# A change to a kernel

A Trainium2 kernel in Tile. Each change is traced through the code before it is run; then its result is given, and at the end why.

## The inputs

From the reference program:

~~~python
D_MODEL = 1024
BATCH = 1
SEQ = 1024
DEPTH = 1
MIX_WIDTH = D_MODEL
MLA_WIDTH = MIX_WIDTH // 2
RET_WIDTH = MIX_WIDTH - MLA_WIDTH
MLA_HEADS = 4
MLA_NOPE_DIM = 128
MLA_ROPE_DIM = 64
MLA_QK_DIM = MLA_NOPE_DIM + MLA_ROPE_DIM
MLA_V_DIM = MLA_WIDTH // MLA_HEADS
MLA_Q_RANK = 256
MLA_KV_RANK = 128
Q_BLOCK = 128
RET_HEADS = 4
RET_HEAD_DIM = RET_WIDTH // RET_HEADS
RET_CHUNK = 128
MEM_TOKENS = 256
CROSS_HEADS = 4
CROSS_HEAD_DIM = D_MODEL // CROSS_HEADS
N_GROUPS = 4
EXPERTS_PER_GROUP = 8
N_EXPERTS = N_GROUPS * EXPERTS_PER_GROUP
TOP_K = 2
EXPERT_FF = 256
ROPE_BASE = 10000.0
EPS = 1e-6
NEG_INF = -1e30
IN_SPLITS = (MLA_Q_RANK, MLA_KV_RANK, MLA_ROPE_DIM, RET_WIDTH, RET_WIDTH, RET_WIDTH, RET_WIDTH)
IN_COLS = sum(IN_SPLITS)
kernel_name = 'hybrid_mla_retention_hmoe_block'
~~~

The reference program's inputs, by name, type and shape:

~~~text
x: float32 [1, 1024, 1024]
mem: float32 [1, 256, 1024]
positions: int32 [1, 1024]
attn_norm_g: float32 [1, 1024]
w_in: float32 [1, 1024, 2496]
mla_q_norm_g: float32 [1, 256]
mla_w_uq: float32 [1, 256, 768]
mla_kv_norm_g: float32 [1, 128]
mla_w_ukv: float32 [1, 128, 1024]
mla_q_qk_g: float32 [1, 192]
mla_k_qk_g: float32 [1, 192]
ret_gn_g: float32 [1, 512]
w_out: float32 [1, 1024, 1024]
cross_norm_g: float32 [1, 1024]
mem_norm_g: float32 [1, 1024]
cross_w_q: float32 [1, 1024, 1024]
cross_w_kv: float32 [1, 1024, 2048]
cross_q_qk_g: float32 [1, 256]
cross_k_qk_g: float32 [1, 256]
cross_w_o: float32 [1, 1024, 1024]
moe_norm_g: float32 [1, 1024]
router_w_group: float32 [1, 1024, 4]
router_b_group: float32 [1, 4]
router_w_expert: float32 [1, 1024, 32]
router_b_expert: float32 [1, 32]
expert_w_gate: float32 [1, 32, 1024, 256]
expert_w_up: float32 [1, 32, 1024, 256]
expert_w_down: float32 [1, 32, 256, 1024]
~~~

## The kernel

This version passes the check below. Parts that the changes do not touch are left out, as marked.

~~~python
import math
from contextlib import ExitStack
import numpy as np
import concourse.bass as bass
import concourse.tile as tile
from concourse import mybir
from concourse._compat import with_exitstack
import concourse._compat as _compat
def _quiet(msg, *args, **kwargs):
    pass
_compat.warn_once_per_call_stack = _quiet
_compat.log.warn_once_per_call_stack = _quiet
# ... lines 13 to 21 left out
OP = mybir.AluOpType
AX = mybir.AxisListType
PSUM = bass.MemoryType.PSUM
DRAM = bass.MemoryType.DRAM
S = 1024
D = 1024
NT = 8
EPS = 1e-6
NE = 32
FF = 256
CAP = 128
OUT_ROWS = S + 128
# ... lines 34 to 43 stand in the diff
C1 = 6.28125
# ... lines 45 to 48 left out
def shape_constants():
    lg = np.log(1.0 - 2.0 ** (-5.0 - np.arange(NH)))
    t = np.arange(S, dtype=np.float64) + 1.0
# ... lines 52 to 62 left out
    c["slot"][:, 128] = S + j
# ... lines 64 to 66 left out
    f = np.float32(10000.0) ** (-np.arange(half, dtype=np.float32) / np.float32(half))
# ... lines 68 to 70 left out
_CONST_NAMES = ["ident", "tri", "neg", "dec", "freq", "tok", "slot", "pick"]
# ... lines 72 to 88 stand in the diff
        mm(out, sH, mL, start=False, stop=False)
        mm(out, sL, mH, start=False, stop=stop)
    def split(self, H, L, src, scale=None):
        nc = self.nc
        if scale is None:
            nc.scalar.activation(H, src, AF.Copy)
            nc.vector.tensor_tensor(L, src, H.bitcast(F32), OP.subtract)
        else:
            nc.scalar.activation(H, src, AF.Copy, scale=scale)
# ... lines 98 to 105 left out
    def wpiece(self, srcs, n, gains, name):
        raw = self.wtile().rearrange("p (k n) -> p k n", k=2)
        H = self.W.tile([128, 2, 512], F32R, name="wh", tag="wh", bufs=WB)
        L = self.W.tile([128, 2, 512], F32R, name="wl", tag="wl", bufs=WB)
# ... lines 110 to 133 left out
    def constants(self):
        nc, a, sm = self.nc, self.a, self.sm
        self.ident = sm.tile([128, 128], F32, name="ident", bufs=1)
        nc.sync.dma_start(self.ident, a["c_ident"])
        self.mhalf = sm.tile([128, 1], F32, name="mhalf", bufs=1)
        nc.gpsimd.memset(self.mhalf, -0.5)
        warm = sm.tile([128, 1], F32, name="warm", bufs=1)
        nc.gpsimd.tensor_tensor(warm, self.mhalf, self.mhalf, OP.mult)
        nc.gpsimd.tensor_tensor(warm, warm, self.mhalf, OP.pow)
        self.gain = {}
        self.load_gain("attn_norm_g", 8)
    def late_constants(self):
# ... lines 146 to 152 stand in the diff
        self.identb = sm.tile([128, 128], BF, name="identb", bufs=1)
        nc.vector.tensor_copy(self.identb, self.ident)
        self.dec = sm.tile([128, NT, 2, NH], F32, name="dec", bufs=1)
# ... lines 156 to 163 left out
    def pos_tables(self):
        nc, a, sm = self.nc, self.a, self.sm
        pi = sm.tile([128, NT], I32, name="posi", bufs=1)
        nc.sync.dma_start(pi, a["positions"][0].rearrange("(t p) -> p t", p=128))
        pf = sm.tile([128, NT], F32, name="posf", bufs=1)
# ... lines 169 to 186 stand in the diff
            nc.vector.scalar_tensor_tensor(fl(red), fl(n), -C3, fl(red), OP.mult, OP.add)
# ... lines 188 to 194 stand in the diff
    def mla_tables(self):
        nc, sm = self.nc, self.sm
        self.rt = {}
        gg = []
        for name in ("mla_q_qk_g", "mla_k_qk_g"):
            g = self.a[name][0]
            gb = self.small([128, 64], "gb")
            nc.sync.dma_start(gb, g[128:192].partition_broadcast(128))
# ... lines 203 to 210 stand in the diff
                nc.vector.tensor_tensor(Sn[:, :, s], self.sin[s][:, :, ::2], bc(1 - s), OP.mult)
# ... lines 212 to 234 stand in the diff
            self.nc.scalar.activation(t[:, :m * 128], tr[:, :m * 128], AF.Copy)
        return [t[:, i * 128:(i + 1) * 128] for i in range(m)]
    def square(self, acc, src, scale=1.0):
        n = 1
        for k in src.shape[1:]:
# ... lines 240 to 242 left out
        self.nc.scalar.activation(j, src, AF.Square, accum_out=acc, scale=scale)
# ... lines 244 to 247 left out
    def wtile(self, name="raw"):
        return self.W.tile([128, 1024], F32, name=name, tag="raw", bufs=3)
    def phase_a(self):
        nc, a, sm = self.nc, self.a, self.sm
        x = a["x"][0]
        self.ss1 = sm.tile([128, NT], F32, name="ss1", bufs=1)
        self.ssx = sm.tile([128, NT, 2], F32, name="ssx", bufs=1)
        self.r1 = sm.tile([128, NT], F32, name="r1", bufs=1)
        self.xT = []
        w_in = a["w_in"][0]
        wc = None
        for tb in range(NT):
            xt = self.wtile("xin")
# ... lines 261 to 267 stand in the diff
                t0 = {1: 0, 3: 2, 7: 4}[tb]
                nc.vector.tensor_tensor(self.ss1[:, t0:tb + 1], self.ssx[:, t0:tb + 1, 0], self.ssx[:, t0:tb + 1, 1],
                                        OP.add)
                self.inv_rms(self.r1[:, t0:tb + 1], self.ss1[:, t0:tb + 1], D, "r1")
# ... lines 272 to 280 stand in the diff
            nc.sync.dma_start(self.cd[tb * 128:(tb + 1) * 128, :], c)
            if "c" in self.dbg:
                nc.sync.dma_start(self.dbg["c"][tb * 128:(tb + 1) * 128, :], c)
    def phase_b(self):
        nc, a, sm = self.nc, self.a, self.sm
# ... lines 286 to 288 left out
        vs = sm.tile([128, NT, NH], F32, name="vs", bufs=1)
        nc.vector.tensor_tensor(vs, self.dec[:, :, 0, :], r2[:, :, None].to_broadcast([128, NT, NH]), OP.mult)
        os = sm.tile([128, NT, NH], F32, name="os", bufs=1)
        nc.vector.tensor_tensor(os, self.dec[:, :, 1, :], self.r1[:, :, None].to_broadcast([128, NT, NH]), OP.mult)
        rh = sm.tile([128, NT], F32, name="rh", bufs=1)
        nc.vector.tensor_scalar(rh, self.r1, 0.5, None, OP.mult)
# ... lines 295 to 313 stand in the diff
                t1 = wk[:, :256].rearrange("p (q s c) -> p q s c", q=2, s=2)
                nc.vector.tensor_tensor(t1, y, self.cos[:, tb, None, None, :].to_broadcast([128, 2, 2, 64]), OP.mult)
                qk = wk[:, 256:].rearrange("p (q s c) -> p q s c", q=2, s=2)
                for s in range(2):
                    nc.vector.tensor_tensor(qk[:, :, s], y[:, :, 1 - s],
# ... lines 319 to 329 stand in the diff
                o = sc[:, 128:256]
# ... lines 331 to 333 left out
                if tb < NT - 1:
                    nc.tensor.matmul(state[:, :128], qkf[:, 128:], v, start=(tb == 0), stop=(tb == NT - 2),
                                     skip_group_check=True)
                    ssb = self.small([128, 128], "ssb")
                    nc.scalar.activation(ssb, state[:, :128], AF.Copy)
# ... lines 339 to 357 left out
    def rope_mla(self, out, y, tb, name, heads):
        nc = self.nc
        C, Sn = self.rt[name]
# ... lines 361 to 366 left out
    def phase_c(self):
        nc, a, sm = self.nc, self.a, self.sm
# ... lines 369 to 372 left out
        wukv = self.wpiece([wkv[:, i * 512:(i + 1) * 512] for i in range(2)], 512, [gkv, gkv], "ukv")
# ... lines 374 to 405 stand in the diff
                    self.square(st[:, 2 * i + h:2 * i + h + 1], p[:, h])
                q = self.slot([128, 3, 128], name="qn")
# ... lines 408 to 443 stand in the diff
                rows = slice(64 * hh, 64 * hh + 64)
# ... lines 445 to 451 stand in the diff
                             g < ng - 1)
                    if g == ng - 1:
                        nc.tensor.matmul(s[:, k1 - k0 - 128:k1 - k0], self.identb, self.negb, start=False, stop=True)
                    nc.vector.tensor_reduce(mx[:, g:g + 1], sn, axis=AX.X, op=OP.max)
                    sc.append((sn, k0, k1))
# ... lines 457 to 459 left out
                nc.vector.scalar_tensor_tensor(nb, mx[:, 0:1], -1.0, fq[:, h:h + 1], OP.mult, OP.mult)
# ... lines 461 to 467 stand in the diff
                if ng == 2:
# ... lines 469 to 471 left out
                PT = []
# ... lines 473 to 479 stand in the diff
            oa = self.slot([128, NH, 128], name="oa")
            nc.scalar.activation(oa, po.rearrange("p (h c) -> p h c", h=NH), AF.Copy)
            for dst in [self.mad] + ([self.dbg["mixa"]] if "mixa" in self.dbg else []):
                nc.sync.dma_start(dst.rearrange("(h v) t -> v h t", h=NH)[:, :, tk], oa)
    def phase_d(self):
        nc, a, sm = self.nc, self.a, self.sm
        x = a["x"][0]
        go = sm.tile([128, 8], F32, name="go", bufs=1)
        nc.vector.memset(go[:, :4], 1.0)
        nc.sync.dma_start(go[:, 4:8], a["ret_gn_g"][0].rearrange("(k p) -> p k", p=128))
        self.sx1 = sm.tile([128, NT, 2], F32, name="sx1", bufs=1)
        w = a["w_out"][0]
        oT = [None] * NT
        self.x1T = [[] for _ in range(NT)]
        for c in range(2):
            cols = slice(c * 512, (c + 1) * 512)
            wc = self.wchunk(lambda k: w[k * 128:(k + 1) * 128, cols], 512, go)
            for tb in range(NT):
                rows = slice(tb * 128, (tb + 1) * 128)
                if c == 0:
                    ma = self.slot([128, NH, 128], name="ma")
# ... lines 501 to 516 stand in the diff
        t = self.small([128, NT], "t8")
        nc.vector.tensor_tensor(t, self.sx1[:, :, 0], self.sx1[:, :, 1], OP.add)
        self.inv_rms(self.rx1, t, D, "rx1")
    def phase_e0(self):
        nc, a, sm = self.nc, self.a, self.sm
# ... lines 522 to 528 left out
        mT = []
        for m in range(2):
            mt = self.wtile("mem")
            nc.sync.dma_start(mt, a["mem"][0][m * 128:(m + 1) * 128, :])
            sq = self.small([128, 4], "sqm")
            for i in range(2):
                self.square(sq[:, i:i + 1], mt[:, i * 512:(i + 1) * 512])
# ... lines 536 to 552 stand in the diff
                ph = p.rearrange("p (h c) -> p h c", h=2)
                st = self.small([128, 2], "stk")
                for h in range(2):
                    self.square(st[:, h:h + 1], ph[:, h])
                f = self.small([128, 2], "fk")
# ... lines 558 to 564 stand in the diff
                    ms = slice(m * 128, (m + 1) * 128)
                    self.split(self.cK[h][0][:, d, ms], self.cK[h][1][:, d, ms], tr[:, i * 128:(i + 1) * 128],
                               ggc[:, d:d + 1])
    def phase_e(self):
        nc, a, sm = self.nc, self.a, self.sm
        w = a["cross_w_q"][0]
        for c in range(2):
# ... lines 572 to 578 stand in the diff
                st = self.small([128, 2], "stq")
                for h in range(2):
                    self.square(st[:, h:h + 1], q[:, h * 256:(h + 1) * 256])
# ... lines 582 to 589 stand in the diff
                        self.mm3(s[:, h * 256:(h + 1) * 256], qT[2 * h + d][0], qT[2 * h + d][1], K[0][:, d], K[1][:, d],
                                 d == 0, d == 1)
                mx = self.small([128, 2], "cmx")
                nc.vector.tensor_reduce(mx, s.rearrange("p (h c) -> p h c", h=2), axis=AX.X, op=OP.max)
# ... lines 594 to 596 left out
                P = self.slot([128, 512], name="cP")
                for h in range(2):
                    hs = slice(h * 256, (h + 1) * 256)
                    nc.scalar.activation(P[:, hs], s[:, hs], AF.Exp, bias=nb[:, h:h + 1], scale=f[:, h:h + 1],
                                         accum_out=su[:, h:h + 1])
                rc = self.small([128, 2], "crc")
                nc.vector.reciprocal(rc, su)
# ... lines 604 to 611 stand in the diff
                    for m in range(2):
                        nc.tensor.matmul(po[:, i * 128:(i + 1) * 128], self.cV[m][c][:, vs], PT[2 * h + m],
                                         start=(m == 0), stop=(m == 1))
                oc = self.slot([128, 512], name="oc")
                nc.scalar.activation(oc, po, AF.Copy)
                for dst in [self.ocd] + ([self.dbg["oc"]] if "oc" in self.dbg else []):
                    nc.sync.dma_start(dst[c * 512:(c + 1) * 512, tb * 128:(tb + 1) * 128].rearrange(
                        "(k p) t -> p k t", p=128), oc.rearrange("p (k t) -> p k t", k=4))
    def phase_f(self):
        nc, a, sm = self.nc, self.a, self.sm
# ... lines 622 to 628 left out
        oT = [None] * NT
        x2 = [None] * NT
        s2 = sm.tile([128, NT, 3], F32, name="s2", bufs=1)
        r2 = sm.tile([128, NT], F32, name="rx2", bufs=1)
        for c in range(2):
            cols = slice(c * 512, (c + 1) * 512)
            wc = self.wchunk(lambda k: w[k * 128:(k + 1) * 128, cols], 512, None)
            for tb in range(NT):
                rows = slice(tb * 128, (tb + 1) * 128)
# ... lines 638 to 651 stand in the diff
                if c == 0:
                    continue
                nc.sync.dma_start(self.out[rows, :], x2[tb])
                if "x2" in self.dbg:
# ... lines 656 to 662 stand in the diff
                                                   r2[:, tb:tb + 1], gb.rearrange("t (p k) -> t k p", k=8)[:, ks],
# ... lines 664 to 674 stand in the diff
                                         stop=(i + k == 4))
                nc.vector.tensor_copy(self.logits[:, tb], pl[:, :36])
        self.dump("logits", self.logits.rearrange("p t n -> p (t n)"))
    def route(self):
        nc, a, M = self.nc, self.a, self.M
        t = lambda n, name: M.tile([128, NT, n], F32, name=name, tag="g_" + name, bufs=1)
        bc = lambda ap, n: ap[:, None, :].to_broadcast([128, NT, n])
        col = lambda ap, n: ap.to_broadcast([128, NT, n])
# ... lines 683 to 690 left out
        slot = M.tile([128, 129], F32, name="slot", bufs=1)
# ... lines 692 to 742 left out
        for i in range(2):
            V.tensor_tensor(pw[i], pw[i], one, OP.mult)
            ohe = B[i][:, :, 2].rearrange("p t (g e) -> p t g e", g=4)
            V.tensor_tensor(ohe, ohg[:, :, :, None].to_broadcast([128, NT, 4, 8]),
                            oh[i][:, :, None, :].to_broadcast([128, NT, 4, 8]), OP.mult)
            V.tensor_tensor(B[i][:, :, 0], B[i][:, :, 2], tok[:, :, None].to_broadcast([128, NT, NE]), OP.mult)
            V.tensor_tensor(B[i][:, :, 1], B[i][:, :, 2], col(pw[i], NE), OP.mult)
        self.dump("B0", B[0].rearrange("p t s e -> p (t s e)"))
        self.dump("B1", B[1].rearrange("p t s e -> p (t s e)"))
        ind = M.tile([128, NT, NE], BF, name="ind", bufs=1)
        V.tensor_tensor(ind, B[0][:, :, 2], B[1][:, :, 2], OP.add)
        trib = M.tile([128, 128], BF, name="trib", bufs=1)
# ... lines 755 to 766 stand in the diff
        V.tensor_reduce(cnt, pc[:, :NE], axis=AX.X, op=OP.max)
# ... lines 768 to 771 left out
        wr = t(NE, "wr")
        place = [M.tile([128, NT], F32, name="place%d" % i, bufs=1) for i in range(2)]
        for i in range(2):
            V.tensor_tensor(wr, pr.rearrange("p (t e) -> p t e", t=NT), B[i][:, :, 2], OP.mult)
            V.tensor_reduce(place[i], wr, axis=AX.X, op=OP.add)
# ... lines 777 to 779 left out
        if "idx" in self.dbg:
            f = M.tile([128, NE], F32, name="idxf", bufs=1)
            V.tensor_copy(f, self.idx)
# ... lines 783 to 789 stand in the diff
                nc.vector.tensor_scalar(A, self.slotrow, self.place[i][:, t:t + 1], None, OP.is_equal)
                nc.tensor.matmul(pl, A, self.B[i][:, t].rearrange("p s e -> p (s e)"), start=(t + i == 0),
                                 stop=(t + i == NT))
        gate = M.tile([128, NE], F32, name="gate", tag="gate", bufs=2)
        nc.vector.tensor_copy(gate, pl[:, NE:2 * NE])
        ix = M.tile([128, NE], F32, name="ixf", tag="ixf", bufs=2)
        nc.vector.tensor_scalar(ix, pl[:, 2 * NE:], -1.0, 1.0, OP.mult, OP.add)
        idx = M.tile([128, NE], I32, name="idx", tag="idx", bufs=2)
        nc.vector.scalar_tensor_tensor(idx, ix, self.slotcol, pl[:, :NE], OP.mult, OP.add)
        return idx, gate
    def overflow(self):
        tc, nc, a, M = self.tc, self.nc, self.a, self.M
        wg, wu, wd = a["expert_w_gate"][0], a["expert_w_up"][0], a["expert_w_down"][0]
        n = nc.values_load(self.nch[0:1, 0:1], min_val=1, max_val=NCHUNK)
        with tc.For_i(1, n):
# ... lines 805 to 809 left out
            with tc.For_i(0, NE) as e:
# ... lines 811 to 815 left out
                nc.gpsimd.indirect_dma_start(out=xg[:CAP], out_offset=None, in_=self.hmd,
                                             in_offset=bass.IndirectOffsetOnAxis(ap=ic[:CAP, :1], axis=0),
                                             bounds_check=S - 1, oob_is_err=False)
                raw = [M.tile([128, 8 * FF], F32, name="raw", tag="raw", bufs=RAWB) for _ in range(3)]
                nc.sync.dma_start(raw[0], wg[bass.ds(e, 1)].rearrange("o (p k) n -> p (o k n)", k=8))
                nc.sync.dma_start(raw[1], wu[bass.ds(e, 1)].rearrange("o (p k) n -> p (o k n)", k=8))
# ... lines 822 to 843 stand in the diff
                    nc.scalar.activation(y[:, i * 512:(i + 1) * 512], py, AF.Copy)
                nc.gpsimd.indirect_dma_start(out=self.out, out_offset=bass.IndirectOffsetOnAxis(ap=ic[:CAP, :1], axis=0),
                                             in_=y[:CAP], in_offset=None, compute_op=OP.add)
    def expert_act(self, p, gate):
        nc, M = self.nc, self.M
# ... lines 849 to 851 left out
        pj = lambda ap: ap.rearrange("t (p j) -> t j p", j=2)
        nc.vector.scalar_tensor_tensor(act, pj(sl), gate, pj(p[:, FF:]), OP.mult, OP.mult)
        return act.rearrange("t j p -> t (j p)")
    def moe(self):
        nc, a, M = self.nc, self.a, self.M
# ... lines 857 to 864 left out
        for e in range(NE):
# ... lines 866 to 869 left out
            raw = [M.tile([128, 8 * FF], F32, name="raw", tag="raw", bufs=RAWB) for _ in range(3)]
# ... lines 871 to 873 left out
            W = []
            for j in range(4):
                H = M.tile([128, 2, 2, FF], F32R, name="H", tag="H", bufs=HB)
                L = M.tile([128, 2, 2, FF], F32R, name="L", tag="L", bufs=HB)
                for i in range(2):
                    self.split(H[:, :, i], L[:, :, i],
                               raw[i].rearrange("p (k n) -> p k n", k=8)[:, 2 * j:2 * j + 2])
                W += [(H[:, k].rearrange("p s n -> p (s n)"), L[:, k].rearrange("p s n -> p (s n)")) for k in range(2)]
            Wd = []
            for j in range(2):
                H = M.tile([128, D], F32R, name="H", tag="H", bufs=HB)
                L = M.tile([128, D], F32R, name="L", tag="L", bufs=HB)
                self.split(H, L, raw[2][:, j * D:(j + 1) * D])
# ... lines 887 to 902 stand in the diff
            self.split(aH, aL, tr[:, :FF])
# ... lines 904 to 910 stand in the diff
# ... lines 911 to 913 left out
    def run(self):
        tc = self.tc
# ... lines 916 to 922 stand in the diff
            self.cd = dr.tile([S, 448], F32, name="cd")
            self.mrd = dr.tile([S, 512], F32, name="mrd")
            self.mad = dr.tile([512, S], F32, name="mad")
# ... lines 926 to 953 stand in the diff
# ... lines 954 to 976 left out
~~~

## The check

Each version is built for the chip and then run in the instruction-level simulator with its race detector on. The run must end, and the outputs must be finite and agree with the reference within bounds. A version can fail by a data race, a semaphore race, a deadlock, NaN or inf, wrong values, a read of memory that it has not written, or a refusal by the build. The simulator fills memory that was never written with NaN and refuses most reads of bytes that still belong to an earlier tile. Tile gives a tile its slot at its first write; tiles of one tag take their slots in the order in which the code first writes them, while other ready work may be reordered; a deadlock over slots is found when the kernel is built. The race detector takes semaphore waits and drains, with what follows from them, as order. Queue order serves between TensorE's matmuls and transposes, except in the row-tile case below; on another engine it does not order a compute instruction's write after an earlier compute instruction's read, whatever the distance. It also counts as data races, when nothing orders them, two engines on one PSUM bank and 32-partition quadrant, reads included; two matmuls from different row tiles of one tiling mode into one bank and quadrant; and two Pool instructions in which different Q7 cores both read or both write the same 16 partitions, the cores being counted from each operand's start partition. A wait on an engine's compute instruction covers its earlier compute instructions. Most reads of SBUF or PSUM bytes last written under another tensor's name are refused, padding included.

## Change 1, to the kernel above

~~~diff
--- before.py
+++ after.py
@@ -34,10 +34,6 @@
 NCHUNK = -(-S // CAP)
 NH = 4
 WB = 4
-TS = 42
-MMB = 5
-SMB = 1
-TRB = 2
 RAWB = 8
 HB = 8
 TWO_PI = 2.0 * math.pi
@@ -72,17 +68,17 @@
 class Layer:
     def __init__(self, tc, a, out, dbg=None, stop=None):
         self.tc, self.nc, self.a, self.out, self.dbg, self.stop = tc, tc.nc, a, out, dbg or {}, stop
-    def slot(self, shape, dtype=F32, name="t"):
-        return self.T.tile(shape, dtype, name=name, tag="T")
+    def slot(self, shape, dtype=F32, name="t", bufs=2):
+        return self.P.tile(shape, dtype, name=name, tag=name, bufs=bufs)
     def small(self, shape, name, dtype=F32, bufs=2):
         return self.sm.tile(shape, dtype, name=name, tag=name, bufs=bufs)
-    def mmbank(self, n=512, name="mm"):
-        t = self.ps.tile([128, 512], F32, name=name, tag="mm", bufs=MMB)
+    def bank(self, role, n=512):
+        t = self.ps.tile([128, 512], F32, name="ps_" + role, tag=role, bufs=self.banks[role])
         return t[:, :n]
-    def trbank(self, name="tr"):
-        return self.ps.tile([128, 512], F32, name=name, tag="tr", bufs=TRB)
-    def smbank(self, name="smp"):
-        return self.ps.tile([128, 512], F32, name=name, tag="sm", bufs=SMB)
+    def psum(self, **banks):
+        assert sum(banks.values()) <= 8
+        self.banks = banks
+        return self.tc.tile_pool(name="ps_" + "_".join(banks), bufs=1, space=PSUM, reuse_waits="tile")
     def mm3(self, out, sH, sL, mH, mL, start, stop):
         mm = self.nc.tensor.matmul
         mm(out, sH, mH, start=start, stop=False)
@@ -146,7 +142,7 @@
         nc, a, sm = self.nc, self.a, self.sm
         self.tri = sm.tile([128, 128], F32, name="tri", bufs=1)
         nc.sync.dma_start(self.tri, a["c_tri"])
-        negf = self.slot([128, 128], name="negf")
+        negf = self.slot([128, 128], name="negf", bufs=1)
         nc.sync.dma_start(negf, a["c_neg"])
         self.negb = sm.tile([128, 128], BF, name="negb", bufs=1)
         nc.vector.tensor_copy(self.negb, negf)
@@ -169,18 +165,18 @@
         nc.vector.tensor_copy(pf, pi)
         fr = sm.tile([128, 64], F32, name="freq", bufs=1)
         nc.sync.dma_start(fr, a["c_freq"])
-        ang = self.slot([128, NT, 64], name="ang")
+        ang = self.slot([128, NT, 64], name="ang", bufs=1)
         for t in range(NT):
             nc.vector.tensor_scalar(ang[:, t], fr, pf[:, t:t + 1], None, OP.mult)
-        self.cos = self.slot([128, NT, 64], name="cos")
-        sn = self.slot([128, NT, 64], name="sn")
+        self.cos = self.slot([128, NT, 64], name="cos", bufs=1)
+        sn = self.slot([128, NT, 64], name="sn", bufs=1)
         for dst, sh in ((self.cos, math.pi / 2), (sn, 0.0)):
-            n = self.slot([128, NT, 64], name="n")
+            n = self.slot([128, NT, 64], name="n", bufs=1)
             nc.vector.tensor_scalar(n, ang, 1.0 / TWO_PI, MAGIC + sh / TWO_PI if sh == 0.0 else 0.25, OP.mult, OP.add)
             if sh:
                 nc.vector.tensor_scalar(n, n, MAGIC, None, OP.add)
             nc.vector.tensor_scalar(n, n, MAGIC, None, OP.subtract)
-            red = self.slot([128, NT, 64], name="red")
+            red = self.slot([128, NT, 64], name="red", bufs=1)
             fl = lambda x: x.rearrange("p t c -> p (t c)")
             nc.vector.scalar_tensor_tensor(fl(red), fl(n), -C1, fl(ang), OP.mult, OP.add)
             nc.vector.scalar_tensor_tensor(fl(red), fl(n), -C2, fl(red), OP.mult, OP.add)
@@ -188,7 +184,7 @@
             nc.vector.tensor_scalar(red, red, sh, PI_IN, OP.add, OP.min)
             nc.vector.tensor_scalar(red, red, -PI_IN, None, OP.max)
             nc.scalar.activation(dst, red, AF.Sin)
-        ms = self.slot([128, NT, 64], name="ms")
+        ms = self.slot([128, NT, 64], name="ms", bufs=1)
         nc.vector.tensor_scalar(ms, sn, -1.0, None, OP.mult)
         self.sin = [ms, sn]
         self.mla_tables()
@@ -203,8 +199,8 @@
             gn = self.small([128, 1], "gn")
             nc.sync.dma_start(gn, g[0:128][:, None])
             gg.append(gn)
-            C = self.slot([128, NT, 2, 32], name="C" + name)
-            Sn = self.slot([128, NT, 2, 32], name="S" + name)
+            C = self.tab.tile([128, NT, 2, 32], F32, name="C" + name, bufs=1)
+            Sn = self.tab.tile([128, NT, 2, 32], F32, name="S" + name, bufs=1)
             for s in range(2):
                 bc = lambda i: gb[:, None, i * 32:(i + 1) * 32].to_broadcast([128, NT, 32])
                 nc.vector.tensor_tensor(C[:, :, s], self.cos[:, :, ::2], bc(s), OP.mult)
@@ -212,23 +208,23 @@
             self.rt[name] = (C, Sn)
         self.ggn = sm.tile([128, 1], F32, name="ggn", bufs=1)
         nc.vector.tensor_tensor(self.ggn, gg[0], gg[1], OP.mult)
-    def split_T(self, src, m, pool):
-        H = pool.tile([128, 512], F32R, name="TH", tag="T")
-        L = pool.tile([128, 512], F32R, name="TL", tag="T")
+    def split_T(self, src, m, name, bufs):
+        H = self.slot([128, 512], F32R, name + "H", bufs)
+        L = self.slot([128, 512], F32R, name + "L", bufs)
         self.split(H[:, :m * 128], L[:, :m * 128], src)
         return [(H[:, i * 128:(i + 1) * 128], L[:, i * 128:(i + 1) * 128]) for i in range(m)]
-    def to_T(self, src, nblk, pool):
+    def to_T(self, src, nblk, name, bufs, role="tr"):
         xt = []
         for b in range(0, nblk, 4):
             m = min(4, nblk - b)
-            tr = self.trbank()
+            tr = self.bank(role)
             self.transposes(tr, src[:, b * 128:(b + m) * 128], m)
-            xt += self.split_T(tr[:, :m * 128], m, pool)
+            xt += self.split_T(tr[:, :m * 128], m, name, bufs)
         return xt
-    def to_T1(self, src, m, vector=False):
-        tr = self.trbank()
+    def to_T1(self, src, m, name, bufs, vector=False, role="tr"):
+        tr = self.bank(role)
         self.transposes(tr, src, m)
-        t = self.slot([128, 512], name="TF")
+        t = self.slot([128, 512], F32, name, bufs)
         if vector:
             self.nc.vector.tensor_copy(t[:, :m * 128], tr[:, :m * 128])
         else:
@@ -261,7 +257,7 @@
             nc.sync.dma_start(xt, x[tb * 128:(tb + 1) * 128, :])
             for i in range(2):
                 self.square(self.ssx[:, tb, i:i + 1], xt[:, i * 512:(i + 1) * 512])
-            self.xT.append(self.to_T(xt, 8, self.X))
+            self.xT.append(self.to_T(xt, 8, "xT", 2 * NT))
             if tb == 0:
                 wc = self.wchunk(lambda k: w_in[k * 128:(k + 1) * 128, 0:448], 448, self.gain["attn_norm_g"])
             if tb in (1, 3, 7):
@@ -272,9 +268,9 @@
         self.late_constants()
         self.css = sm.tile([128, NT, 4], F32, name="css", bufs=1)
         for tb in range(NT):
-            p = self.mmbank(448)
+            p = self.bank("pj", 448)
             self.project(p, self.xT[tb], wc)
-            c = self.slot([128, 448], name="c")
+            c = self.slot([128, 448], name="c", bufs=3)
             nc.scalar.activation(c, p, AF.Copy, scale=self.r1[:, tb:tb + 1])
             for i, (o, n) in enumerate(((0, 256), (256, 128), (384, 64))):
                 self.square(self.css[:, tb, i:i + 1], c[:, o:o + n])
@@ -295,19 +291,19 @@
         for h in range(NH):
             wc = self.wchunk(lambda k: w_in[k * 128:(k + 1) * 128, 448:2496].rearrange(
                 "p (g c) -> p g c", g=4)[:, :, h * 128:(h + 1) * 128], 512, self.gain["attn_norm_g"])
-            state = self.ps.tile([128, 512], F32, name="state", tag="sm", bufs=SMB)
+            state = self.bank("st")
             mv = self.small([128, NT, 2], "mv")
-            sg = [self.slot([128, 4, 128], name="sg") for _ in range(2)]
-            mixr = [self.slot([128, 4, 128], name="mixr") for _ in range(2)]
+            sg = [self.slot([128, 4, 128], name="sg", bufs=4) for _ in range(2)]
+            mixr = [self.slot([128, 4, 128], name="mixr", bufs=4) for _ in range(2)]
             ssb = None
             for tb in range(NT):
-                p = self.mmbank()
+                p = self.bank("pj")
                 self.project(p, self.xT[tb], wc)
                 tg = self.small([128, 128], "tg")
                 nc.scalar.activation(tg, p[:, 384:512], AF.Tanh, scale=rh[:, tb:tb + 1])
                 nc.vector.scalar_tensor_tensor(sg[tb // 4][:, tb % 4], tg, 1.0, p[:, 384:512], OP.add, OP.mult)
-                wk = self.slot([128, 512], name="wk")
-                w2 = self.slot([128, 512], name="w2")
+                wk = self.slot([128, 512], name="wk", bufs=3)
+                w2 = self.slot([128, 512], name="w2", bufs=3)
                 v = w2[:, 256:384]
                 nc.scalar.activation(v, p[:, 256:384], AF.Copy, scale=vs[:, tb, h:h + 1])
                 y = p[:, :256].rearrange("p (q s c) -> p q s c", q=2, s=2)
@@ -319,11 +315,11 @@
                                             self.sin[s][:, tb, None, :].to_broadcast([128, 2, 64]), OP.mult)
                 qkf = wk[:, 256:]
                 nc.vector.tensor_tensor(qkf, qkf, wk[:, :256], OP.add)
-                tr = self.trbank()
+                tr = self.bank("tr")
                 self.transposes(tr, qkf, 2)
                 qkT = w2[:, :256]
                 nc.scalar.activation(qkT, tr[:, :256], AF.Copy)
-                sc = self.trbank()
+                sc = self.bank("sc")
                 nc.tensor.matmul(sc[:, :128], qkT[:, 128:], qkT[:, :128], start=True, stop=True)
                 sT = w2[:, 384:]
                 nc.vector.tensor_tensor(sT, sc[:, :128], self.tri, OP.mult)
@@ -374,32 +370,32 @@
         cs = sm.tile([128, NT, 2], F32, name="cs", bufs=1)
         for i, n in enumerate((256, 128)):
             self.inv_rms(cs[:, :, i], self.css[:, :, i], n, "cs")
-        KN = [self.X.tile([128, NH, S], F32R, name="KN%d" % i, tag="KN%d" % i, bufs=1) for i in range(2)]
-        KR = [self.X.tile([128, 2, S], F32R, name="KR%d" % i, tag="KR%d" % i, bufs=1) for i in range(2)]
+        KN = [self.slot([128, NH, S], F32R, "KN%d" % i, 1) for i in range(2)]
+        KR = [self.slot([128, 2, S], F32R, "KR%d" % i, 1) for i in range(2)]
         V = []
         for tb in range(NT):
             tk = slice(tb * 128, (tb + 1) * 128)
-            c = self.slot([128, 448], name="c")
+            c = self.slot([128, 448], name="c", bufs=3)
             nc.sync.dma_start(c, self.cd[tk, :])
             nc.vector.tensor_scalar(c[:, :256], c[:, :256], cs[:, tb, 0:1], None, OP.mult)
             nc.vector.tensor_scalar(c[:, 256:384], c[:, 256:384], cs[:, tb, 1:2], None, OP.mult)
-            cT = self.to_T(c, 3, self.T)
+            cT = self.to_T(c, 3, "cT", 2, "trp")
             st = self.small([128, 8], "st8")
-            pk = []
-            vn = self.X.tile([128, NH, 128], F32, name="vn", tag="T")
+            kn = self.slot([128, NH, 128], name="kn")
+            vn = self.slot([128, NH, 128], F32, "vn", NT)
             for i in range(2):
-                p = self.mmbank()
+                p = self.bank("pj")
                 self.mm3(p, cT[2][0], cT[2][1], wukv[i][0], wukv[i][1], True, True)
                 p = p.rearrange("p (h s c) -> p h s c", h=2, s=2)
                 for h in range(2):
                     self.square(st[:, 4 + 2 * i + h:5 + 2 * i + h], p[:, h, 0])
                 nc.scalar.activation(vn[:, 2 * i:2 * i + 2], p[:, :, 1], AF.Copy)
-                pk.append(p)
+                nc.scalar.activation(kn[:, 2 * i:2 * i + 2], p[:, :, 0], AF.Copy)
             V.append(vn)
             nc.vector.tensor_tensor(st[:, 4:8], st[:, 4:8], self.css[:, tb, 2:3].to_broadcast([128, 4]), OP.add)
             qT = []
             for i in range(2):
-                p = self.mmbank(384)
+                p = self.bank("pj", 384)
                 self.project(p, cT[:2], wuq[i])
                 p = p.rearrange("p (h c) -> p h c", h=2)
                 for h in range(2):
@@ -408,36 +404,34 @@
                 nc.scalar.activation(q[:, :2], p[:, :, :128], AF.Copy)
                 self.rope_mla(q[:, 2].rearrange("p (h s c) -> p h s c", h=2, s=2),
                               p[:, :, 128:].rearrange("p h (s c) -> p h s c", s=2), tb, "mla_q_qk_g", 2)
-                tr = self.trbank()
+                tr = self.bank("trp")
                 self.transposes(tr, q.rearrange("p k c -> p (k c)"), 3)
-                H = self.slot([128, 3, 128], F32R, name="qTH")
-                L = self.slot([128, 3, 128], F32R, name="qTL")
+                H = self.slot([128, 3, 128], F32R, name="qTH", bufs=4)
+                L = self.slot([128, 3, 128], F32R, name="qTL", bufs=4)
                 self.split(H, L, tr[:, :384].rearrange("p (k c) -> p k c", k=3))
                 qT.append((H, L))
             f = self.small([128, 8], "f8")
             self.inv_rms(f, st, 192, "f8")
             fq = self.small([128, 4], "fq")
             nc.vector.tensor_scalar(fq, f[:, :4], 192 ** -0.5, None, OP.mult)
-            kn = self.slot([128, NH, 128], name="kn")
-            for i in range(2):
-                nc.vector.tensor_tensor(kn[:, 2 * i:2 * i + 2], pk[i][:, :, 0],
-                                        f[:, 4 + 2 * i:6 + 2 * i, None].to_broadcast([128, 2, 128]), OP.mult)
+            for h in range(NH):
+                nc.vector.tensor_scalar(kn[:, h], kn[:, h], f[:, 4 + h:5 + h], None, OP.mult)
             krt = self.slot([128, 512], name="krt")
             kr1 = krt[:, 256:320].rearrange("p (h s c) -> p h s c", h=1, s=2)
             self.rope_mla(kr1, c[:, None, 384:448].rearrange("p h (s c) -> p h s c", s=2), tb, "mla_k_qk_g", 1)
             kr = krt[:, :256].rearrange("p (h c) -> p h c", h=NH)
             nc.vector.tensor_tensor(kr, kr1.rearrange("p h s c -> p h (s c)").to_broadcast([128, NH, 64]),
                                     f[:, 4:8, None].to_broadcast([128, NH, 64]), OP.mult)
-            tr = self.trbank()
+            tr = self.bank("trp")
             self.transposes(tr, kn.rearrange("p k c -> p (k c)"), 4)
             self.split(KN[0][:, :, tk], KN[1][:, :, tk], tr.rearrange("p (k c) -> p k c", k=4), self.ggn)
-            tr = self.trbank()
+            tr = self.bank("trp")
             self.transposes(tr, kr.rearrange("p k c -> p (k c)"), 2)
             self.split(KR[0][:, :, tk], KR[1][:, :, tk], tr[:, :256].rearrange("p (k c) -> p k c", k=2))
             nk = tb + 1
             groups = {5: [(0, 384), (384, 640)]}.get(nk) or [(k, min(k + 512, nk * 128)) for k in range(0, nk * 128, 512)]
             ng = len(groups)
-            po = self.smbank("po")
+            po = self.bank("po")
             for h in range(NH):
                 i, hh = divmod(h, 2)
                 qH, qL = qT[i]
@@ -445,7 +439,7 @@
                 mx = self.small([128, 4], "mx")
                 sc = []
                 for g, (k0, k1) in enumerate(groups):
-                    s = self.mmbank()
+                    s = self.bank("sc")
                     sn = s[:, :k1 - k0]
                     self.mm3(sn, qH[:, hh], qL[:, hh], KN[0][:, h, k0:k1], KN[1][:, h, k0:k1], True, False)
                     self.mm3(sn, qH[rows, 2], qL[rows, 2], KR[0][rows, i, k0:k1], KR[1][rows, i, k0:k1], False,
@@ -461,7 +455,7 @@
                 su = self.small([128, 2], "su")
                 P = []
                 for g, (sn, k0, k1) in enumerate(sc):
-                    pt = self.slot([128, 512], name="P")
+                    pt = self.slot([128, 512], name="P", bufs=6)
                     nc.scalar.activation(pt[:, :k1 - k0], sn, AF.Exp, bias=nb, scale=fq[:, h:h + 1],
                                          accum_out=su[:, g:g + 1])
                     P.append(pt)
@@ -473,7 +467,7 @@
                 for g, (sn, k0, k1) in enumerate(sc):
                     n = k1 - k0
                     nc.vector.tensor_scalar(P[g][:, :n], P[g][:, :n], rc, None, OP.mult)
-                    PT += self.to_T1(P[g], n // 128)
+                    PT += self.to_T1(P[g], n // 128, "PT", 6)
                 for kb in range(nk):
                     nc.tensor.matmul(po[:, h * 128:(h + 1) * 128], V[kb][:, h], PT[kb], start=(kb == 0),
                                      stop=(kb == nk - 1))
@@ -501,16 +495,18 @@
                     nc.sync.dma_start(ma, self.mad.rearrange("(h v) t -> v h t", h=NH)[:, :, rows])
                     mr = self.slot([128, 512], name="mr")
                     nc.sync.dma_start(mr, self.mrd[rows, :])
-                    oT[tb] = self.split_T(ma.rearrange("p h c -> p (h c)"), 4, self.T)
-                    oT[tb] += self.to_T(mr, 4, self.T)
-                xr = self.slot([128, 512], name="xr")
+                    oT[tb] = self.split_T(ma.rearrange("p h c -> p (h c)"), 4, "oT", 2 * NT)
+                    oT[tb] += self.to_T(mr, 4, "oT", 2 * NT)
+                xr = self.slot([128, 512], name="xr", bufs=4)
                 nc.sync.dma_start(xr, x[rows, cols])
-                p = self.mmbank()
+                p = self.bank("pj")
                 self.project(p, oT[tb], wc)
                 nc.vector.tensor_tensor(xr, p, xr, OP.add)
                 nc.sync.dma_start(self.x1d[rows, cols], xr)
                 self.square(self.sx1[:, tb, c:c + 1], xr)
-                self.x1T[tb] += self.to_T(xr, 4, self.X)
+                P, self.P = self.P, self.X
+                self.x1T[tb] += self.to_T(xr, 4, "x1T", 2 * NT)
+                self.P = P
                 if "x1" in self.dbg:
                     nc.sync.dma_start(self.dbg["x1"][rows, cols], xr)
         self.rx1 = sm.tile([128, NT], F32, name="rx1", bufs=1)
@@ -536,17 +532,17 @@
             nc.vector.tensor_tensor(sq[:, 2:3], sq[:, 0:1], sq[:, 1:2], OP.add)
             self.inv_rms(sq[:, 3:4], sq[:, 2:3], D, "rm")
             nc.vector.tensor_scalar(mt, mt, sq[:, 3:4], None, OP.mult)
-            mT.append(self.to_T(mt, 8, self.T))
+            mT.append(self.to_T(mt, 8, "mT", 4))
         w = a["cross_w_kv"][0]
-        self.cK = [[self.slot([128, 2, 256], F32R, name="cK") for _ in range(2)] for _ in range(NH)]
+        self.cK = [[self.slot([128, 2, 256], F32R, "cK", 8) for _ in range(2)] for _ in range(NH)]
         self.cV = [[None, None] for _ in range(2)]
         for c in range(4):
             wc = self.wchunk(lambda k: w[k * 128:(k + 1) * 128, c * 512:(c + 1) * 512], 512, self.gain["mem_norm_g"])
             for m in range(2):
-                p = self.mmbank()
+                p = self.bank("pj")
                 self.project(p, mT[m], wc)
                 if c >= 2:
-                    v = self.slot([128, 512], name="cVn")
+                    v = self.slot([128, 512], F32, "cVn", 4)
                     nc.scalar.activation(v, p, AF.Copy)
                     self.cV[m][c - 2] = v
                     continue
@@ -558,7 +554,7 @@
                 self.inv_rms(f, st, 256, "fk")
                 kn = self.slot([128, 2, 256], name="ckn")
                 nc.vector.tensor_tensor(kn, ph, f[:, :, None].to_broadcast([128, 2, 256]), OP.mult)
-                tr = self.trbank()
+                tr = self.bank("tr")
                 self.transposes(tr, kn.rearrange("p h c -> p (h c)"), 4)
                 for i in range(4):
                     h, d = 2 * c + i // 2, i % 2
@@ -572,7 +568,7 @@
             wc = self.wchunk(lambda k: w[k * 128:(k + 1) * 128, c * 512:(c + 1) * 512], 512, self.gain["cross_norm_g"])
             for tb in range(NT):
                 r = self.rx1[:, tb:tb + 1]
-                p = self.mmbank()
+                p = self.bank("pj")
                 self.project(p, self.x1T[tb], wc)
                 q = self.slot([128, 512], name="cq")
                 nc.scalar.activation(q, p, AF.Copy, scale=r)
@@ -582,8 +578,8 @@
                 f = self.small([128, 2], "fcq")
                 self.inv_rms(f, st, 256, "fcq")
                 nc.vector.tensor_scalar(f, f, 1.0 / 16, None, OP.mult)
-                qT = self.to_T(q, 4, self.T)
-                s = self.mmbank()
+                qT = self.to_T(q, 4, "qT", 2)
+                s = self.bank("sc")
                 for h in range(2):
                     K = self.cK[2 * c + h]
                     for d in range(2):
@@ -604,8 +600,8 @@
                 for h in range(2):
                     hs = slice(h * 256, (h + 1) * 256)
                     nc.vector.tensor_scalar(P[:, hs], P[:, hs], rc[:, h:h + 1], None, OP.mult)
-                PT = self.to_T1(P, 4, True)
-                po = self.smbank("cpo")
+                PT = self.to_T1(P, 4, "PT", 2, True, "trb")
+                po = self.bank("po")
                 for i in range(4):
                     h, d = divmod(i, 2)
                     vs = slice(h * 256 + d * 128, h * 256 + d * 128 + 128)
@@ -638,14 +634,14 @@
                 if c == 0:
                     oT[tb] = []
                     for i in range(2):
-                        oc = self.slot([128, 4, 128], name="ocl")
+                        oc = self.slot([128, 4, 128], name="ocl", bufs=4)
                         nc.sync.dma_start(oc, self.ocd[i * 512:(i + 1) * 512, rows].rearrange("(k p) t -> p k t", p=128))
-                        oT[tb] += self.split_T(oc.rearrange("p k t -> p (k t)"), 4, self.T)
+                        oT[tb] += self.split_T(oc.rearrange("p k t -> p (k t)"), 4, "oT", 2 * NT)
                 if c == 0:
-                    x2[tb] = self.X.tile([128, D], F32, name="x2", tag="x2", bufs=10)
+                    x2[tb] = self.slot([128, D], F32, "x2", 10)
                 xr = x2[tb][:, cols]
                 nc.sync.dma_start(xr, self.x1d[rows, cols])
-                p = self.mmbank()
+                p = self.bank("pj")
                 self.project(p, oT[tb], wc)
                 nc.vector.tensor_tensor(xr, p, xr, OP.add)
                 self.square(s2[:, tb, c:c + 1], xr)
@@ -656,7 +652,7 @@
                     nc.sync.dma_start(self.dbg["x2"][rows, :], x2[tb])
                 nc.vector.tensor_tensor(s2[:, tb, 2:3], s2[:, tb, 0:1], s2[:, tb, 1:2], OP.add)
                 self.inv_rms(r2[:, tb:tb + 1], s2[:, tb, 2:3], D, "rx2")
-                hm = self.X.tile([128, 8, 128], F32, name="hm", tag="hm", bufs=3)
+                hm = self.slot([128, 8, 128], F32, "hm", 3)
                 for i in range(2):
                     ks = slice(4 * i, 4 * i + 4)
                     nc.vector.scalar_tensor_tensor(hm[:, ks], x2[tb].rearrange("t (p k) -> t k p", k=8)[:, ks],
@@ -664,11 +660,11 @@
                                                    OP.mult, OP.mult)
                 hmf = hm.rearrange("t k p -> t (k p)")
                 nc.sync.dma_start(self.hmd[rows, :], hmf)
-                pl = self.smbank("pl")
+                pl = self.bank("pl")
                 for i in range(2):
-                    tr = self.trbank()
+                    tr = self.bank("tr")
                     self.transposes(tr, hmf[:, i * 512:(i + 1) * 512], 4)
-                    hT = self.slot([128, 512], name="hT")
+                    hT = self.slot([128, 512], F32, "hT", 4)
                     nc.scalar.activation(hT, tr, AF.Copy)
                     for k in range(4):
                         nc.tensor.matmul(pl[:, :36], hT[:, k * 128:(k + 1) * 128], wr[:, 4 * i + k], start=(i + k == 0),
@@ -755,12 +751,12 @@
         V.tensor_tensor(trib, self.tri, self.ident, OP.subtract)
         ones = M.tile([128, 128], BF, name="ones", bufs=1)
         V.memset(ones, 1.0)
-        pr = self.mmbank(NT * NE)
+        pr = self.bank("ab", NT * NE)
         nc.tensor.matmul(pr, trib, ind.rearrange("p t e -> p (t e)"), start=True, stop=False)
         for t0 in range(NT - 1):
             nc.tensor.matmul(pr[:, (t0 + 1) * NE:], ones, ind[:, t0:t0 + 1].to_broadcast([128, NT - 1 - t0, NE]),
                              start=False, stop=(t0 == NT - 2))
-        pc = self.smbank("pc")
+        pc = self.bank("tr")
         for t0 in range(NT):
             nc.tensor.matmul(pc[:, :NE], ones, ind[:, t0], start=(t0 == 0), stop=(t0 == NT - 1))
         cnt = M.tile([128, 1], F32, name="cnt", bufs=1)
@@ -783,7 +779,7 @@
             nc.sync.dma_start(self.dbg["idx"], f)
     def lists(self):
         nc, M = self.nc, self.M
-        pl = self.mmbank(3 * NE)
+        pl = self.bank("py", 3 * NE)
         for t in range(NT):
             for i in range(2):
                 A = M.tile([128, 128], F32, name="A", tag="A", bufs=3)
@@ -822,22 +818,22 @@
                 nc.sync.dma_start(raw[2], wd[bass.ds(e, 1)].rearrange("o (p k) n -> p (o k n)", k=2))
                 xT = M.tile([128, D], F32, name="xT", tag="y", bufs=2)
                 for b in range(2):
-                    tr = self.trbank()
+                    tr = self.bank("tr")
                     self.transposes(tr, xg[:, b * 512:(b + 1) * 512], 4)
                     nc.vector.tensor_copy(xT[:, b * 512:(b + 1) * 512], tr)
-                p = self.mmbank()
+                p = self.bank("ab")
                 for i in range(2):
                     for k in range(8):
                         nc.tensor.matmul(p[:, i * FF:(i + 1) * FF], xT[:, k * 128:(k + 1) * 128],
                                          raw[i][:, k * FF:(k + 1) * FF], start=(k == 0), stop=(k == 7))
                 act = self.expert_act(p, gc)
-                tr = self.trbank()
+                tr = self.bank("tr")
                 self.transposes(tr, act, 2)
                 aT = M.tile([128, FF], F32, name="sl", tag="sl", bufs=2)
                 nc.vector.tensor_copy(aT, tr[:, :FF])
                 y = M.tile([128, D], F32, name="y", tag="y", bufs=2)
                 for i in range(2):
-                    py = self.mmbank()
+                    py = self.bank("py")
                     for j in range(2):
                         nc.tensor.matmul(py, aT[:, j * 128:(j + 1) * 128],
                                          raw[2][:, j * D + i * 512:j * D + (i + 1) * 512], start=(j == 0), stop=(j == 1))
@@ -887,16 +883,16 @@
                 Wd.append((H, L))
             xT = []
             for b in range(2):
-                tr = self.trbank()
+                tr = self.bank("tr")
                 self.transposes(tr, xg[:, b * 512:(b + 1) * 512], 4)
                 H = M.tile([128, 512], F32R, name="xH", tag="xH", bufs=4)
                 L = M.tile([128, 512], F32R, name="xL", tag="xL", bufs=4)
                 self.split(H, L, tr)
                 xT += [(H[:, i * 128:(i + 1) * 128], L[:, i * 128:(i + 1) * 128]) for i in range(4)]
-            p = self.mmbank()
+            p = self.bank("ab")
             self.project(p, xT, W)
             act = self.expert_act(p, self.gate[:, e:e + 1])
-            tr = self.trbank()
+            tr = self.bank("tr")
             self.transposes(tr, act, 2)
             aH = M.tile([128, FF], F32R, name="aH", tag="aH", bufs=2)
             aL = M.tile([128, FF], F32R, name="aL", tag="aL", bufs=2)
@@ -904,7 +900,7 @@
             y = M.tile([128, D], F32, name="y", tag="y", bufs=2)
             for i in range(2):
                 cs = slice(i * 512, (i + 1) * 512)
-                py = self.mmbank()
+                py = self.bank("py")
                 self.project(py, [(aH[:, j * 128:(j + 1) * 128], aL[:, j * 128:(j + 1) * 128]) for j in range(2)],
                              [(w[0][:, cs], w[1][:, cs]) for w in Wd])
                 nc.scalar.activation(y[:, cs], py, AF.Copy)
@@ -916,7 +912,6 @@
         with ExitStack() as es:
             E = es.enter_context
             self.sm = E(tc.tile_pool(name="sm", bufs=1))
-            self.ps = E(tc.tile_pool(name="ps", bufs=1, space=PSUM))
             dr = E(tc.tile_pool(name="dr", bufs=1, space=DRAM))
             self.x1d = dr.tile([S, D], F32, name="x1d")
             self.hmd = dr.tile([S, D], F32, name="hmd")
@@ -926,28 +921,34 @@
             self.ocd = dr.tile([D, S], F32, name="ocd")
             self.ixd = dr.tile([128, NE], I32, name="ixd")
             self.gtd = dr.tile([128, NE], F32, name="gtd")
-            with ExitStack() as es2:
-                E2 = es2.enter_context
-                self.W = E2(tc.tile_pool(name="W", bufs=1))
-                self.T = E2(tc.tile_pool(name="T", bufs=TS))
-                for ph in ("ab", "c", "d", "f"):
-                    with tc.tile_pool(name="X" + ph, bufs=8 if ph == "c" else 32, reuse_waits="tile") as self.X:
-                        if ph == "ab":
-                            self.constants()
-                            self.phase_a()
-                            self.phase_b()
-                        elif ph == "c":
-                            self.phase_c()
-                        elif ph == "d":
-                            self.phase_d()
-                            if self.stop != "d":
-                                self.phase_e0()
-                                self.phase_e()
-                        elif ph == "f":
-                            self.phase_f()
-                    if self.stop and self.stop in ph or self.stop == "e" and ph == "d":
+            pool = lambda name: tc.tile_pool(name=name, bufs=1, reuse_waits="tile")
+            with pool("W") as self.W:
+                with pool("tab") as self.tab:
+                    with pool("A") as self.P, self.psum(pj=3, tr=2, sc=2, st=1) as self.ps:
+                        self.constants()
+                        self.phase_a()
+                        self.phase_b()
+                    if self.stop == "b":
                         return
-            with tc.tile_pool(name="M", bufs=1, reuse_waits="tile") as self.M:
+                    with pool("C") as self.P, self.psum(pj=2, trp=1, sc=3, tr=1, po=1) as self.ps:
+                        self.phase_c()
+                if self.stop == "c":
+                    return
+                with pool("X") as self.X:
+                    with pool("D") as self.P, self.psum(pj=4, tr=4) as self.ps:
+                        self.phase_d()
+                    if self.stop == "d":
+                        return
+                    with pool("E") as self.P, self.psum(pj=2, tr=2, sc=2, trb=1, po=1) as self.ps:
+                        self.phase_e0()
+                        self.phase_e()
+                if self.stop == "e":
+                    return
+                with pool("F") as self.P, self.psum(pj=4, tr=3, pl=1) as self.ps:
+                    self.phase_f()
+                if self.stop == "f":
+                    return
+            with pool("M") as self.M, self.psum(ab=2, py=3, tr=3) as self.ps:
                 self.route()
                 self.moe()
                 self.overflow()
~~~

### Trace

1. The diff, in order.
- Constants: `TS`, `MMB`, `SMB`, `TRB` go.
- Helpers: `slot` takes from `self.P` with one tag per name, default 2 buffers. `bank(role)` and `psum(**banks)` replace `mmbank`, `trbank`, `smbank`.
- Tables: `negf`, `ang`, `cos`, `sn`, `n`, `red`, `ms` get 1 buffer; the MLA tables move to `self.tab`.
- `split_T`, `to_T`, `to_T1` take a name, a count and (the last two) a role.
- Phases a and b: tags `xT`, `c`, `sg`, `mixr`, `wk`, `w2`; banks `pj`, `tr`, `sc`, `st`.
- Phase c: `KN`, `KR`, `vn`, `kn`, `qTH`, `qTL`, `P`, `PT`; banks `pj`, `trp`, `sc`, `tr`, `po`. `kn` is filled by ScalarE copies and scaled in place.
- Phases d, e, f: `oT`, `x1T` (through a swap of `self.P`), `mT`, `cK`, `cVn`, `qT`, `PT`, `ocl`, `x2`, `hm`, `hT`.
- Route, lists, moe, overflow: banks `ab`, `py`, `tr`.
- `run`: pools per phase, SBUF and PSUM.

2. Do the bank sums fit, and does each role exist in its phase? Sums: 3+2+2+1=8, 2+1+3+1+1=8, 4+4=8, 2+2+2+1+1=8, 4+3+1=8, 2+3+3=8. Each tile is [128, 512] F32, 2 KiB, one bank. Phases a and b ask for `pj`, `tr`, `st`, `sc`. Phase c asks for `trp`, `pj`, `po`, `sc`, and `tr` by the default of `to_T1`. Phase d asks for `pj` and `tr`. Phase e asks for `pj`, `tr`, `sc`, `trb`, `po`; `self.to_T1(P, 4, "PT", 2, True, "trb")` matches `(src, m, name, bufs, vector, role)`. Phase f asks for `pj`, `tr`, `pl`; the last part asks for `ab`, `py`, `tr`. `self.banks` is set when each `with` is entered. No key is missing.

3. Could two MLA tables share one slot? `self.tab.tile(..., name="C" + name, bufs=1)` runs for two names, and all four tiles stay live through phase c. If the tag were the variable name, C would need two slots and have one. The passing code has `place = [M.tile([128, NT], F32, name="place%d" % i, bufs=1) for i in range(2)]`, both live together without a tag, so a distinct name gives a distinct tag. Four slots of 2048 bytes result.

4. Angle tables. `n` and `red` are made twice with 1 buffer. Trip 1 writes `n`, derives `red`, and `nc.scalar.activation(dst, red, AF.Sin)` is the last read. Trip 2's first write of each needs only that earlier chain. `cos`, `sn`, `ms` are made once; phase b reads them while pool A is open, and phase c reads `self.rt` in `tab`, which closes only after C.

5. Counts of long-lived tiles, phases a and b. `to_T(xt, 8, "xT", 16)` runs b = 0, 4: two H and two L per tb. At tb=0 slots 0-1, at tb=3 slots 6-7, at tb=7 slots 14-15 of each tag: 16 needed, 16 given. `sg` and `mixr` take 2 per head out of 4, so head 2 waits for head 0, which has no need of head 2. `state` is one bank per head, closed at `stop=(tb == NT - 2)`; head 1's tb=0 write waits for the last reads of head 0. Phase b's two `tr` and two `sc` banks serve one tile of each per tb.

6. Phase c banks. At tb=0, `trp` holds cT and is drained by `split`; then q for i=0, q for i=1, kn, kr in turn, each drained before anything later is needed. `pj` serves ukv 0, ukv 1, uq 0, uq 1. Does an early `pj` still wait on `f`, which needs the later ones? `pk` is gone: `nc.scalar.activation(kn[:, 2 * i:2 * i + 2], p[:, :, 0], AF.Copy)` empties it before `f` exists. So 2 banks suffice. Keeping `pk` with two banks would have closed a cycle through `st[:, 2 * i + h]`; its removal clears that.

7. Phase c scores. nk=1 gives one group, nk=5 gives 384 and 256, nk=8 gives 512 and 512. At most 2 of 3 `sc` banks are needed, 2 of 6 `P`, 2 of 6 `PT`. `po` is one bank over four heads; its reader `oa` depends only on those matmuls. V holds 8 of 8 `vn`; `qTH` takes 2 per tb of 4.

8. Is `kn` right? Head 2i+h is copied from `p[:, h, 0]`, its square goes to `st[:, 4 + 2 * i + h]`, and the new line scales `kn[:, h]` by `f[:, 4 + h:5 + h]`, h = 0..3. For head 3 that is column 7, written with i=1, h=1. The product is the old one. The copy is ScalarE, PSUM to SBUF; the scale is VectorE in place, fp32, with a [P, 1] scalar. All 512 columns are written before the transposes. Tile tracks the dependency between the two engines by tile access.

9. Phase d. `oT` gets one H and L from `split_T` and one from `to_T` per tb: 16 of 16, kept through c=1. `x1T` gets one per (c, tb): 16 of 16, in pool X, since `P, self.P = self.P, self.X` surrounds `to_T` and `self.P = P` restores it. X outlives D and closes after E, so phase e reads live tiles, eight blocks per tb.

10. Phases e and f. `mT`: 2 per m, 4 of 4. `cK`: 4 heads times 2, 8 of 8. `cVn`: c=2,3 with two m, 4 of 4. `qT` and `PT` one per tb of 2. Phase f `oT`: two `split_T` per tb, 16 of 16; `x2` 8 live of 10; `hT` one per half of 4. The single `pl` bank is read by the copy to `logits` before the next tb's start.

11. Space in bytes. W is 3·4096 + 8·4096 = 45056. The old peak above sm was W + 42·2048 + 65536 = 196608, and it built. D: 4096 + 4096 + 65536 + 8192 = 81920, with X 65536 and W: 192512, leaving 4096 below the old peak. C: 49152 + 16384 + 5376 + 8192 + 4096 + 3072 + 12288 + 4096 + 12288 + 12288 + 4096 = 131328, with tab 8192 and W: 184576. A: 65536 + 512 + 12288 + 5376 + 16384 + 12288 = 112384, with tab and W: 165632. F: 8192 + 65536 + 40960 + 12288 + 8192 = 135168, with W: 180224. The scratch of `square` (lines 240 to 242) and any in `rope_mla` are left out. Two 2 KiB buffers for the former would bring D exactly to the old peak. The Trainium skill's SBUF page gives about 208 KiB usable, 212992 bytes.

12. Does handing banks from one phase to the next open a PSUM conflict or stale bits? The Trainium skill's PSUM page says any two engines on one bank and quadrant collide, reads included. Each new pool has `reuse_waits="tile"`, and its tiles are first written by TensorE, ordered after the earlier users. M already took over SBUF that way. Accumulating groups open with `start`, so old bits are cleared, and reads stay inside written columns: `tr[:, :m * 128]`, `pl[:, :36]`, `s[:, :k1 - k0]`.

13. Does anything cross a pool boundary unsafely? `c`, `mrd`, `mad`, `x1d`, `ocd` go through DRAM tiles in `dr`, still open. `ggn`, `css`, `r1`, `rx1`, `negb`, `identb` are in `sm`. `self.logits` is allocated in an unprinted part; all pools but sm and ps were closed before M in the passing code too, so it likely did not live in the removed T.

14. Weighing. No printed line fails. The riskiest new access is the ScalarE write of `kn` with the in-place scale; it closes by `f[:, 4 + h:5 + h]` and by the emptied `pj` banks. What remains open is unprinted `slot` callers holding more than two tiles, and `reuse_waits` on PSUM. The forecast is a pass.

Verdict before the run: it passes the check (chance of passing: 84 in 100).

### Result

The version passed the check.

## Why change 1 passed

A near version deadlocked:

~~~text
DeadlockException: Deadlock detected!
Tile wh_4793 (needed by I-4797, InstActivation from kernel.py::93) is waiting for a slot of tag 'wh' (without tag= or offset=, a tile's tag is its name) of pool 'W' (bufs=4); all of that tag's slots are held by wh_2578, wh_2587, wh_2596, wh_4784.
Tile raw_5275 (needed by I-5278, InstDMACopy from kernel.py::110) is waiting for a slot of tag 'raw' (without tag= or offset=, a tile's tag is its name) of pool 'W' (bufs=3); all of that tag's slots are held by raw_4792, raw_4801, raw_4810.
[cut]
~~~

From that version to this one:

~~~diff
--- before.py
+++ after.py
@@ -382,5 +382,5 @@
             cT = self.to_T(c, 3, "cT", 2, "trp")
             st = self.small([128, 8], "st8")
-            pk = []
+            kn = self.slot([128, NH, 128], name="kn")
             vn = self.slot([128, NH, 128], F32, "vn", NT)
             for i in range(2):
@@ -391,5 +391,5 @@
                     self.square(st[:, 4 + 2 * i + h:5 + 2 * i + h], p[:, h, 0])
                 nc.scalar.activation(vn[:, 2 * i:2 * i + 2], p[:, :, 1], AF.Copy)
-                pk.append(p)
+                nc.scalar.activation(kn[:, 2 * i:2 * i + 2], p[:, :, 0], AF.Copy)
             V.append(vn)
             nc.vector.tensor_tensor(st[:, 4:8], st[:, 4:8], self.css[:, tb, 2:3].to_broadcast([128, 4]), OP.add)
@@ -415,8 +415,6 @@
             fq = self.small([128, 4], "fq")
             nc.vector.tensor_scalar(fq, f[:, :4], 192 ** -0.5, None, OP.mult)
-            kn = self.slot([128, NH, 128], name="kn")
-            for i in range(2):
-                nc.vector.tensor_tensor(kn[:, 2 * i:2 * i + 2], pk[i][:, :, 0],
-                                        f[:, 4 + 2 * i:6 + 2 * i, None].to_broadcast([128, 2, 128]), OP.mult)
+            for h in range(NH):
+                nc.vector.tensor_scalar(kn[:, h], kn[:, h], f[:, 4 + h:5 + h], None, OP.mult)
             krt = self.slot([128, 512], name="krt")
             kr1 = krt[:, 256:320].rearrange("p (h s c) -> p h s c", h=1, s=2)
~~~

The riskiest place is the `pj` tag in phase c, cut to two banks by `self.psum(pj=2, trp=1, sc=3, tr=1, po=1)`. Each block writes four `pj` tiles: two from `wukv`, then two from `wuq`. The factor `f` comes from `st`, whose first four columns are squares of the two `wuq` tiles.

The near version kept both `wukv` banks in `pk` until a multiply by `f`. The third `pj` tile then had no slot, while the reads that would free one waited on that third tile's squares. Here `nc.scalar.activation(kn[:, 2 * i:2 * i + 2], p[:, :, 0], AF.Copy)` empties each bank before `f` exists, and the scaling runs in SBUF. The factor stays right: head `h` uses `f[:, 4 + h:5 + h]`.

The rule is from the code and the message: a tile waits while its tag's slots are held. The printed message names only `wh` and `raw`. Likely `wh_2578`, `wh_2587` and `wh_2596` are phase c's three weight pieces, stuck because phase c cannot finish, and the `pj` wait is in the cut part; only the `pk` and `kn` lines differ. In the earlier kernel `MMB = 5` covered the four banks. The build found the deadlock, so nothing reached a chip.

The trace in hindsight. The forecast was right. Step 6 decided it: "Keeping `pk` with two banks would have closed a cycle through `st[:, 2 * i + h]`", the near version's fault. Step 13 is false in "all pools but sm and ps were closed before M": `dr` was also entered on the outer stack and stayed open. Its conclusion about T is unaffected. The byte sums of step 11 recount correctly. Steps 11, 13 and 14 rested partly on left-out lines, the scratch of `square` and the allocation of `self.logits` among them; the pass settles that the build found space and no slot cycle. Step 3's inference is confirmed by the message, "a tile's tag is its name". Step 14's doubt about `reuse_waits` on PSUM, which step 12 relied on, is settled for the checker only; a chip was not run.

To carry over. When a shared PSUM tag is cut to fewer banks, count the tiles held together whose last read waits on a value computed from later tiles of the same tag; with that tag and that order of first writes kept, they must be emptied first, or the tag needs a bank for each of them and for the later tiles in flight.
